# A change to a kernel

A Trainium2 kernel in Tile. Each change is traced through the code before it is run; then its result is given, and at the end why.

## The inputs

From the reference program:

~~~python
D_MODEL = 1024
BATCH = 1
SEQ = 256
DEPTH = 4
N_MIXERS = 3
HEAD_DIM = 64
RMS_EPS = 1e-6
NSA_HEADS = 16
NSA_GROUPS = 4
NSA_REP = NSA_HEADS // NSA_GROUPS
NSA_KV = NSA_GROUPS * HEAD_DIM
CMP_BLOCK = 32
CMP_STRIDE = 16
CMP_HIDDEN = 256
SLC_BLOCK = 64
SLC_TOPK = 16
WINDOW = 512
WIN_QBLOCK = 128
NSA_Q_CHUNK = 64
NSA_IN = NSA_HEADS * HEAD_DIM + 6 * NSA_KV + 3 * NSA_HEADS
NSA_SPLITS = [NSA_HEADS * HEAD_DIM + i * NSA_KV for i in range(7)]
MOBA_HEADS = 16
MOBA_BLOCK = 256
MOBA_TOPK = 3
MOBA_Q_CHUNK = 32
CONV_WIDTH = 3
D_FF = -(-8 * D_MODEL // (3 * 256)) * 256
kernel_name = "hybrid_nsa_moba_shortconv_trunk"
_drawn_inputs = setup_inputs
def setup_inputs(seed: int = 0) -> dict:
    key = jax.random.key(seed)
    ks = jax.random.split(key, 20)
    f32 = jnp.float32
    n_a = (DEPTH + 2) // 3
    n_b = (DEPTH + 1) // 3
    n_c = DEPTH // 3
    def w(k, shape, fan_in):
        return jax.random.normal(k, shape, f32) * (fan_in ** -0.5)
    def gain(k, shape):
        return 1.0 + 0.02 * jax.random.normal(k, shape, f32)
    return {
        "x": jax.random.normal(ks[0], (BATCH, SEQ, D_MODEL), f32),
        "norm_mix": gain(ks[1], (DEPTH, D_MODEL)),
        "norm_ffn": gain(ks[2], (DEPTH, D_MODEL)),
        "norm_final": gain(ks[3], (D_MODEL,)),
        "ffn_w_gate": w(ks[4], (DEPTH, D_MODEL, D_FF), D_MODEL),
        "ffn_w_up": w(ks[5], (DEPTH, D_MODEL, D_FF), D_MODEL),
        "ffn_w_down": w(ks[6], (DEPTH, D_FF, D_MODEL), D_FF),
        "nsa_w_in": w(ks[7], (n_a, D_MODEL, NSA_IN), D_MODEL),
        "nsa_w_out": w(ks[8], (n_a, NSA_HEADS * HEAD_DIM, D_MODEL), NSA_HEADS * HEAD_DIM),
        "nsa_cmp_pos_k": 0.1 * jax.random.normal(ks[9], (n_a, CMP_BLOCK, HEAD_DIM), f32),
        "nsa_cmp_pos_v": 0.1 * jax.random.normal(ks[10], (n_a, CMP_BLOCK, HEAD_DIM), f32),
        "nsa_cmp_k_w1": w(ks[11], (n_a, CMP_BLOCK * HEAD_DIM, CMP_HIDDEN), CMP_BLOCK * HEAD_DIM),
        "nsa_cmp_k_w2": w(ks[12], (n_a, CMP_HIDDEN, HEAD_DIM), CMP_HIDDEN),
        "nsa_cmp_v_w1": w(ks[13], (n_a, CMP_BLOCK * HEAD_DIM, CMP_HIDDEN), CMP_BLOCK * HEAD_DIM),
        "nsa_cmp_v_w2": w(ks[14], (n_a, CMP_HIDDEN, HEAD_DIM), CMP_HIDDEN),
        "moba_w_in": w(ks[15], (n_b, D_MODEL, 3 * MOBA_HEADS * HEAD_DIM), D_MODEL),
        "moba_w_out": w(ks[16], (n_b, MOBA_HEADS * HEAD_DIM, D_MODEL), MOBA_HEADS * HEAD_DIM),
        "conv_w_in": w(ks[17], (n_c, D_MODEL, 3 * D_MODEL), D_MODEL),
        "conv_w": w(ks[18], (n_c, CONV_WIDTH, D_MODEL), CONV_WIDTH),
        "conv_w_out": w(ks[19], (n_c, D_MODEL, D_MODEL), D_MODEL),
    }
def setup_inputs(seed=0):
    import zlib
    import numpy as np
    out = dict(_drawn_inputs(seed))
    spreads = {}
    factors = {'norm_final': 3.001, 'nsa_cmp_pos_k': 6.399}
    for name, (base, spread) in spreads.items():
        noise = np.random.default_rng([zlib.crc32(name.encode()), seed]).standard_normal(out[name].shape)
        drawn = base * np.exp(spread * noise) if base else spread * noise
        out[name] = __import__('jax').numpy.asarray(drawn.astype(out[name].dtype))
    for name, factor in factors.items():
        out[name] = (out[name] * factor).astype(out[name].dtype)
    return out
~~~

## The kernel

This version passes the check below.

~~~python
from contextlib import ExitStack
import numpy as np
import concourse.bass as bass
import concourse.tile as tile
from concourse import mybir
from concourse.masks import make_identity
F32 = mybir.dt.float32
F32R = mybir.dt.float32r
AF = mybir.ActivationFunctionType
OP = mybir.AluOpType
AX = mybir.AxisListType
PSUM = bass.MemoryType.PSUM
P = 128
D = 1024
S = 256
KT = D // P
NT = S // P
DFF = 2816
FT = DFF // P
DH = 64
EPS = 1e-6
QSCALE = 0.125
NEG = -3.0e38
PART = 8
LAYERS = range(4)
AHEAD = 5
RAW_BUFS = 4
W_BUFS = 5
PR_BUFS = 4
FF_BUFS = 24
ROW_BUFS = 7
PT_BUFS = 5
PS_BUFS = {"A": 4, "B": 3, "C": 1}
NSA_ORDER = ("A K0 q K3 F q F K1 F q F E G K2 q C c0 s D q s T t0 V q s T P q P s T P q T s "
             "c1 s P T t1 s P T s P T P T P").split()
MOBA_ORDER = ("V0 k k V1 q q k k s s q q T s k q s P T k T P q s P T q q P T k s T k s P s P T T P P").split()
LO = {"V": "vp", "q": "vp", "nsa_out": "p", "moba_out": "vvvp", "G": "vvp", "K": "vp", "A": "vp", "moba_q": "p", "moba_V": "vp", "moba_k": "vvvp"}
HI = {"q": "aav", "A": "aav", "G": "aav", "K": "av", "nsa_out": "a", "moba_out": "v", "moba_k": "avv", "moba_V": "aav", "moba_q": "avv", "V": "a"}
OUT_BANKS = "AAAB"
CMP_BANK = "B"
GELU = "vector"
CONE = "vector"
NPAIR = 8
NCMP = 15
TANH_C = 0.7978845608028654
class Kernel:
    def __init__(self, ctx, tc, ap):
        self.tc, self.nc, self.ap = tc, tc.nc, ap
        self.const = ctx.enter_context(tc.tile_pool(name="const", bufs=1))
        self.wp = ctx.enter_context(tc.tile_pool(name="wp", bufs=3))
        self.work = ctx.enter_context(tc.tile_pool(name="work", bufs=2))
        self.ps = ctx.enter_context(tc.tile_pool(name="ps", bufs=2, space=PSUM))
        self.pos = 0
        self.raw = {}
        self.parts = {}
        self.nblk = ap["w"].shape[0]
        self.names = [step for step, name, _, c in stream()
                      for _ in range(len(c) // P * (FT if name == "ffn_w_down" else 4 if step == "F" else KT))][::PART]
        self.n = 0
    def uid(self, s):
        self.n += 1
        return f"{s}_{self.n}"
    def sb(self, shape, tag, dt=F32, bufs=2):
        return self.work.tile(shape, dt, tag=tag, name=self.uid(tag), bufs=bufs)
    def ff(self, shape, dt=F32R):
        return self.work.tile(shape, dt, tag="ff", name=self.uid("ff"), bufs=FF_BUFS)
    def row(self):
        return self.sb([P, S], "row", bufs=ROW_BUFS)
    def bank(self, tag):
        return self.ps.tile([P, 512], F32, tag=tag, name=self.uid("ps" + tag), bufs=PS_BUFS[tag])
    def load_part(self, q, cut=1):
        t = self.wp.tile([P, PART * P], F32, tag="raw", name=f"raw{q}", bufs=RAW_BUFS)
        n = PART * P // cut
        for i in range(cut):
            self.nc.sync.dma_start(t[:, i * n:(i + 1) * n], self.ap["w"][q, :, i * n:(i + 1) * n])
        self.raw[q] = t
    def split_part(self, q):
        nc = self.nc
        if self.names[q] == "F":
            t = self.wp.tile([P, PART * P], F32, tag="whi", name=f"wf{q}", bufs=W_BUFS)
            nc.sync.dma_start(t, self.ap["w"][q])
            self.parts[q] = (t, t)
            return
        if q not in self.raw:
            self.load_part(q)
        src = self.raw.pop(q)
        hi = self.wp.tile([P, PART * P], F32R, tag="whi", name=f"whi{q}", bufs=W_BUFS)
        lo = self.wp.tile([P, PART * P], F32R, tag="wlo", name=f"wlo{q}", bufs=W_BUFS)
        lo_eng, hi_eng = (e.get(self.names[q], d) for e, d in ((LO, "v"), (HI, "a")))
        eng = {"p": nc.gpsimd, "v": nc.vector}[lo_eng[q % len(lo_eng)]]
        copy = {"a": nc.scalar.copy, "v": nc.vector.tensor_copy}[hi_eng[q % len(hi_eng)]]
        n = PART * P // (2 if q < 4 else 1)
        for o in range(0, PART * P, n):
            c = slice(o, o + n)
            copy(hi[:, c], src[:, c])
            eng.tensor_tensor(out=lo[:, c], in0=src[:, c], in1=hi[:, c].bitcast(F32), op=OP.subtract)
        self.parts[q] = (hi, lo)
    def take(self, n=1):
        q, o = divmod(self.pos, PART)
        assert o + n <= PART
        for x in range(q, min(q + AHEAD, self.nblk)):
            if x not in self.parts:
                self.split_part(x)
        self.pos += n
        hi, lo = self.parts[q]
        return hi[:, o * P:(o + n) * P], lo[:, o * P:(o + n) * P]
    def mm3(self, out, wt, act, first, last):
        mm = self.nc.tensor.matmul
        mm(out, wt[0], act[0], start=first, stop=False)
        mm(out, wt[0], act[1], start=False, stop=False)
        mm(out, wt[1], act[0], start=False, stop=last)
    def group(self, outs, acts):
        n = len(acts)
        for k, a in enumerate(acts):
            if k == n - 1 and self.sums is None:
                self.rms_sums()
            for o in outs:
                self.mm3(o, self.take(), (a[:, 0, :], a[:, 1, :]), k == 0, k == n - 1)
    def split(self, dst, src):
        self.nc.scalar.copy(dst[:, 0], src)
        self.nc.vector.tensor_tensor(out=dst[:, 1], in0=src, in1=dst[:, 0].bitcast(F32), op=OP.subtract)
    def prep(self, k, norm):
        nc = self.nc
        h = self.h[k]
        g = self.gain[:, norm, k:k + 1]
        if k == 0:
            self.at = [None] * KT
            self.scaled_rows = []
            self.ssq = None
        if norm < 8:
            a = self.work.tile([P, 2, S], F32R, tag="at", name=self.uid("at"), bufs=8)
            nc.vector.tensor_scalar(a[:, 0, :], h, g, None, op0=OP.mult)
            nc.vector.scalar_tensor_tensor(a[:, 1, :], h, g, a[:, 0, :].bitcast(F32), op0=OP.mult, op1=OP.subtract)
            self.at[k] = a
        else:
            hg = self.row()
            nc.vector.tensor_scalar(hg, h, g, None, op0=OP.mult)
            self.scaled_rows.append(hg)
        if k == 0:
            self.ssq = self.sb([P, S], "ssq", bufs=1)
            nc.scalar.activation(self.ssq, h, AF.Square)
            return
        sq = self.row()
        nc.scalar.activation(sq, h, AF.Square)
        if k < KT - 1:
            nc.gpsimd.tensor_tensor(out=self.ssq, in0=self.ssq, in1=sq, op=OP.add)
        else:
            self.sq = sq
    def turn_rows(self, k):
        if k == 0:
            self.turned = [[self.bank(c) for _ in range(NT)] for c in "AB"]
        for t in range(NT):
            c = slice(k % 4 * P, (k % 4 + 1) * P)
            self.nc.tensor.transpose(self.turned[k // 4][t][:, c], self.scaled_rows[k][:, t * P:(t + 1) * P],
                                     self.ident)
    def rms_sums(self):
        nc = self.nc
        pt = self.sums = self.bank("C" if self.norm == 8 else "B")
        for t in range(NT):
            c = slice(t * P, (t + 1) * P)
            nc.tensor.matmul(pt[:, t:t + 1], self.ssq[:, c], self.ones, start=True, stop=False)
            nc.tensor.matmul(pt[:, t:t + 1], self.sq[:, c], self.ones, start=False, stop=True)
    def rms_tokens(self):
        nc = self.nc
        v = self.sb([P, NT], "var")
        nc.vector.tensor_scalar(v, self.sums[:, :NT], 1.0 / D, EPS, op0=OP.mult, op1=OP.add)
        self.rstd = self.sb([P, NT], "rstd")
        nc.gpsimd.tensor_tensor(out=self.rstd, in0=v, in1=self.mhalf, op=OP.pow)
    def rms_rows(self):
        nc = self.nc
        pb = self.bank("B")
        for t in range(NT):
            nc.tensor.transpose(pb[:, t * P:(t + 1) * P], self.rstd[:, t:t + 1].to_broadcast([P, P]), self.ident)
        self.rb = self.sb([P, S], "rb", bufs=1)
        nc.vector.tensor_copy(self.rb, pb[:, :S])
    def begin(self, norm):
        self.norm, self.sums, self.rstd, self.rb = norm, None, None, None
        self.late = []
        return self.at
    def project(self, puts, at):
        ps = [self.bank("AABB"[i])[:, :S] for i in range(len(puts))]
        self.group(ps, at)
        self.late += zip(puts, ps)
        if self.rstd is None:
            self.rms_tokens()
            return
        if self.rb is None:
            self.rms_rows()
        for put, p in self.late:
            put(p)
        self.late = []
    def out_proj(self, acts, norm):
        m = 0
        for n in (4, 1, 1, 1, 1):
            ps = [self.bank(OUT_BANKS[i])[:, :S] for i in range(n)]
            self.group(ps, acts)
            for i, p in enumerate(ps):
                h = self.h[m + i]
                self.nc.vector.tensor_tensor(out=h, in0=p, in1=h, op=OP.add)
            for i in range(n):
                self.prep(m + i, norm)
            if norm == 8:
                for k in range(max(m - 4, 0), m + n - 4):
                    self.turn_rows(k)
            m += n
    def ffn(self, norm):
        nc = self.nc
        hs, at = [], self.begin(norm)
        def act(gu):
            sg, hf = self.row(), self.row()
            nc.scalar.activation(sg, gu[:, 0, :], AF.Silu)
            nc.vector.tensor_tensor(out=hf, in0=sg, in1=gu[:, 1, :], op=OP.mult)
            h2 = self.ff([P, 2, S])
            self.split(h2, hf)
            hs.append(h2)
        def products():
            p = self.bank("A").rearrange("p (a s) -> p a s", a=2)
            self.group([p[:, 0, :]], at)
            self.group([p[:, 1, :]], at)
            return p
        ps = [self.bank(c)[:, :S] for c in "AABB"]
        self.group(ps, at)
        self.rms_tokens()
        p = products()
        self.rms_rows()
        for f in range(2):
            gu = self.sb([P, 2, S], "gu")
            for i in range(2):
                nc.vector.tensor_tensor(out=gu[:, i, :], in0=ps[2 * f + i], in1=self.rb, op=OP.mult)
            act(gu)
        for f in range(2, FT):
            p = p if f == 2 else products()
            gu = self.sb([P, 2, S], "gu")
            nc.vector.tensor_tensor(out=gu, in0=p, in1=self.rb[:, None, :].to_broadcast([P, 2, S]), op=OP.mult)
            act(gu)
        self.out_proj(hs, norm + 1)
    def scaled(self, p):
        f = self.row()
        self.nc.vector.tensor_tensor(out=f, in0=p, in1=self.rb, op=OP.mult)
        return f
    def values(self, at, put):
        ws = [self.take(4) for _ in range(KT)]
        ps = [self.bank("A") for _ in range(NT)]
        mm = self.nc.tensor.matmul
        for k, a in enumerate(at):
            if k == KT - 1 and self.sums is None:
                self.rms_sums()
            for t, p in enumerate(ps):
                s = slice(t * P, (t + 1) * P)
                mm(p, a[:, 0, s], ws[k][0], start=(k == 0), stop=False)
                mm(p, a[:, 0, s], ws[k][1], start=False, stop=False)
                mm(p, a[:, 1, s], ws[k][0], start=False, stop=(k == KT - 1))
        if self.rstd is None:
            self.rms_tokens()
        for t, p in enumerate(ps):
            put(t, p)
    def softmax(self, cols, gates):
        nc = self.nc
        pr = self.sb([P, 3 * S], "pr", bufs=PR_BUFS)
        mn = self.sb([P, 4], "mn", bufs=3)
        den = self.sb([P, 4], "den", bufs=3)
        rc = self.sb([P, 4], "rc", bufs=3)
        for j, (src, c) in enumerate(cols):
            n = c.stop - c.start
            nc.vector.tensor_tensor_reduce(pr[:, c], src, self.mask[:, S - n:], -QSCALE, 3.0e38, OP.add, OP.min,
                                           mn[:, j:j + 1])
        for j, (src, c) in enumerate(cols):
            nc.scalar.activation(pr[:, c], pr[:, c], AF.Exp, bias=mn[:, j:j + 1],
                                 scale=-1.0, accum_out=den[:, j:j + 1])
        nc.vector.reciprocal(rc, den)
        for j, (src, c) in enumerate(cols):
            nc.gpsimd.tensor_scalar(pr[:, c], pr[:, c], rc[:, j:j + 1], gates[j], op0=OP.mult, op1=OP.mult)
        return pr
    def steps(self, order, does):
        n = {}
        for step in order:
            k = step[0]
            n[k] = int(step[1:]) if step[1:] else n.get(k, -1) + 1
            does[k](n[k])
    def put_keys(self, dst, p):
        nc = self.nc
        f = self.scaled(p)
        for i in range(2):
            r = slice(i * DH, (i + 1) * DH)
            nc.scalar.copy(dst[r, 0, i, :], f[r])
            nc.vector.tensor_tensor(out=dst[r, 1, i, :], in0=f[r], in1=dst[r, 0, i, :].bitcast(F32), op=OP.subtract)
    def pad_keys(self):
        for kt in self.keys:
            for a in range(2):
                self.nc.gpsimd.memset(kt[(1 - a) * DH:(2 - a) * DH, :, a, :].bitcast(F32), 0.0)
    def moba(self, norm):
        nc, at = self.nc, self.begin(norm)
        mm = nc.tensor.matmul
        v = [[], []]
        def put_values(t, p):
            r = self.rstd[:, t:t + 1]
            for c in range(2):
                x = self.ff([P, 2, S])
                src = p[:, c * S:(c + 1) * S]
                nc.scalar.activation(x[:, 0, :], src, AF.Identity, scale=r)
                nc.vector.scalar_tensor_tensor(x[:, 1, :], src, r, x[:, 0, :].bitcast(F32), op0=OP.mult,
                                               op1=OP.subtract)
                v[t].append(x)
        qs, outs, prs, pend = [], [], [], []
        def project_k(p):
            self.project([lambda x: self.put_keys(self.keys[p % 4], x)], at)
        def project_q(p):
            q = self.ff([P, 2, S])
            self.project([lambda x: self.split(q, self.scaled(x))], at)
            qs.append(q)
        def scores(p):
            q, kt = qs[p], self.keys[p % 4]
            s = []
            for t in range(NT):
                n = (t + 1) * P
                o = self.bank("A")[:, :2 * n].rearrange("p (a s) -> p a s", a=2)
                c = slice(t * P, (t + 1) * P)
                mm(o, q[:, 0, c], kt[:, 0, :, :n], start=True, stop=False)
                mm(o, q[:, 1, c], kt[:, 0, :, :n], start=False, stop=False)
                mm(o, q[:, 0, c], kt[:, 1, :, :n], start=False, stop=True)
                s.append(o)
            cols = [(s[t][:, i], slice((t + i) * S if t else i * P, (t + i + 1) * S if t else (i + 1) * P))
                    for t in range(NT) for i in range(2)]
            prs.append(self.softmax(cols, [1.0] * 4))
        def turn(p):
            pr = prs[p]
            b0, b1 = self.bank("B"), self.bank("B")
            for i in range(2):
                nc.tensor.transpose(b0[:, i * S:i * S + P], pr[:, i * P:(i + 1) * P], self.ident)
                o = (1 + i) * S
                nc.tensor.transpose(b0[:, i * S + P:(i + 1) * S], pr[:, o:o + P], self.ident)
                nc.tensor.transpose(b1[:, i * P:(i + 1) * P], pr[:, o + P:o + S], self.ident)
            t0 = self.sb([P, 2, 512], "pt", F32R, bufs=PT_BUFS)
            t1 = self.sb([P, 2, S], "pt", F32R, bufs=PT_BUFS)
            self.split(t0, b0)
            self.split(t1, b1[:, :S])
            pend.append((t0, t1))
        def weigh(p):
            t0, t1 = pend[p]
            o = self.bank("C")
            c = slice((p % 2) * P, (p % 2 + 1) * P)
            v0, v1 = ([v[t][p // 2][:, i, c] for i in range(2)] for t in range(2))
            self.mm3(o, v0, (t0[:, 0], t0[:, 1]), True, False)
            x = [t1[:, i].rearrange("p (a s) -> p a s", a=2) for i in range(2)]
            self.mm3(o.rearrange("p (a s) -> p a s", a=2)[:, :, P:], v1, x, False, True)
            d = self.ff([P, 2, S])
            for i in range(2):
                r = slice(i * DH, (i + 1) * DH)
                src = o[r, i * S:(i + 1) * S]
                nc.scalar.copy(d[r, 0, :], src)
                nc.vector.tensor_tensor(out=d[r, 1, :], in0=src, in1=d[r, 0, :].bitcast(F32), op=OP.subtract)
            outs.append(d)
        self.steps(MOBA_ORDER, {"V": lambda _: self.values(at, put_values), "k": project_k, "q": project_q,
                                "s": scores, "T": turn, "P": weigh})
        self.out_proj(outs, norm + 1)
    def nsa(self, j, norm):
        nc, at = self.nc, self.begin(norm)
        mm = nc.tensor.matmul
        w2 = self.sb([P, 2, 2, P], "w2", bufs=1)
        nc.sync.dma_start(w2, self.ap["w2"][j])
        pos = self.sb([P, 2, 16], "pos", bufs=1)
        nc.sync.dma_start(pos, self.ap["cpos"][j])
        xs = [self.sb([P, 656], "pt", bufs=PT_BUFS) for _ in range(2)]
        for a in range(2):
            nc.gpsimd.memset(xs[a][:, 512:], 0.0)
            x = xs[a][:, 512:640].rearrange("p (r c) -> p r c", c=16)
            for i in range(2):
                nc.vector.tensor_copy(x[:, :, i], pos[:, a, 8 * i:8 * i + 8])
        def put_raw(a, gp):
            def put(p):
                f = self.scaled(p)
                for i in range(2):
                    src = f[i * DH:(i + 1) * DH].rearrange("p (c r i) -> p i r c", i=2, r=8)
                    o = (2 * gp + i) * P
                    dst = xs[a][:, o:o + P].rearrange("p (r c) -> p r c", c=16)
                    nc.vector.tensor_copy(dst[:DH], src[:, 0])
                    nc.scalar.copy(dst[DH:], src[:, 1])
            return put
        def project_raw(_):
            self.project([put_raw(a, gp) for a in range(2) for gp in range(2)], at)
        def put_keys(b, gp):
            def put(p):
                f = self.scaled(p)
                for i in range(2):
                    kk = self.keys[2 * gp + i]
                    r, o = slice(i * DH, (i + 1) * DH), slice((1 - i) * DH, (2 - i) * DH)
                    nc.scalar.copy(kk[r, 0, b, :], f[r])
                    nc.scalar.copy(kk[o, 0, b, :], f[r])
                    for eng, d in ((nc.vector, r), (nc.gpsimd, o)):
                        eng.tensor_tensor(out=kk[d, 1, b, :], in0=f[r], in1=kk[r, 0, b, :].bitcast(F32),
                                          op=OP.subtract)
            return put
        gates = self.sb([P, NT, 48], "gates", bufs=1)
        def put_gates(p):
            f = self.scaled(p)
            pg = self.bank("B")
            for t in range(NT):
                nc.tensor.transpose(pg[:, t * P:(t + 1) * P], f[:, t * P:(t + 1) * P], self.ident)
            nc.scalar.activation(gates, pg[:, :S].rearrange("p (t c) -> p t c", t=NT)[:, :, 80:], AF.Exp, scale=-1.0)
            nc.vector.tensor_scalar(gates, gates, 1.0, None, op0=OP.add)
            nc.vector.reciprocal(gates, gates)
        qs = []
        def project_q(_):
            q = self.ff([P, 2, S])
            def put(p):
                f = self.scaled(p)
                for i in range(2):
                    r, o = slice(i * DH, (i + 1) * DH), slice((1 - i) * DH, (2 - i) * DH)
                    nc.scalar.copy(q[r, i, :], f[r])
                    nc.vector.tensor_tensor(out=q[o, i, :], in0=f[r], in1=q[r, i, :].bitcast(F32), op=OP.subtract)
            self.project([put], at)
            qs.append(q)
        hidden, vc, zk = [], [], self.zk
        pc = []
        def compress(n):
            if n == 0:
                pc.append(self.bank("B")[:, :320].rearrange("p (n c) -> p n c", n=4))
            for jj in range(4 * n, 4 * n + 4):
                w = self.take(4)[0]
                for i in range(4):
                    a, hf = divmod(i, 2)
                    x = xs[a]
                    src = bass.AP(tensor=x.tensor, offset=x.offset + jj % 8 * 16 + jj // 8,
                                  ap=[list(x.ap[0]), [P, 5], [1, 16]])
                    mm(pc[0][:, 2 * hf + a], w[:, i * P:(i + 1) * P], src, start=(jj == 0 and i == 0),
                       stop=(jj == 15), skip_group_check=True)
        def activate(_):
            eng = getattr(nc, GELU)
            p4 = pc[0]
            pb = self.sb([P, 4], "pb", bufs=1)
            nc.vector.tensor_copy(pb, p4[:, :, 64])
            x, ht = self.row(), self.row()
            x4 = x.rearrange("p (n c) -> p n c", n=4)
            nc.vector.tensor_tensor(out=x4, in0=p4[:, :, :64], in1=pb[:, :, None].to_broadcast([P, 4, DH]), op=OP.add)
            nc.scalar.activation(ht, x, AF.Square)
            eng.tensor_scalar(ht, ht, 0.044715, 1.0, op0=OP.mult, op1=OP.add)
            eng.tensor_tensor(out=ht, in0=ht, in1=x, op=OP.mult)
            nc.scalar.activation(ht, ht, AF.Tanh, scale=TANH_C)
            eng.tensor_scalar(ht, ht, 1.0, 0.5, op0=OP.add, op1=OP.mult)
            eng.tensor_tensor(out=x, in0=ht, in1=x, op=OP.mult)
            hidden.append(x.rearrange("p (i c) -> p i c", i=2))
        def compress_keys(_):
            gt = hidden[0]
            pk = self.bank("B")
            for i in range(2):
                mm(pk[:, :DH], w2[:, 0, i, :], gt[:, i, :DH], start=(i == 0), stop=(i == 1))
            src = pk[:, :DH].rearrange("p (g c) -> p g c", g=4)
            nc.scalar.copy(zk[:, :, 112:128], src)
            nc.vector.tensor_tensor(out=zk[:, :, 240:256], in0=src, in1=zk[:, :, 112:128].bitcast(F32), op=OP.subtract)
        def compress_values(_):
            gt = hidden[0]
            pv = self.bank("B")
            reps = []
            for g in range(4):
                rep = self.row().rearrange("p (i a c) -> p i a c", i=2, c=16)
                c = slice(DH + g * 16, DH + g * 16 + 16)
                nc.vector.tensor_copy(rep, gt[:, :, None, c].to_broadcast([P, 2, 8, 16]))
                reps.append(rep)
                x = self.ff([P, 4, P])
                nc.gpsimd.memset(x.bitcast(F32), 0.0)
                vc.append(x)
            for g in range(4):
                for i in range(2):
                    mm(pv[:, g * P:(g + 1) * P], reps[g][:, i].rearrange("p a c -> p (a c)"), w2[:, 1, i, :],
                       start=(i == 0), stop=(i == 1))
            for g in range(4):
                x, o = vc[g], g * P
                for r in range(4):
                    rows = slice(r * 32, (r + 1) * 32)
                    nc.scalar.copy(x[rows, r, :DH], pv[rows, o:o + DH])
                    nc.vector.tensor_tensor(out=x[rows, r, DH:], in0=pv[rows, o + DH:o + P],
                                            in1=x[rows, r, :DH].bitcast(F32), op=OP.subtract)
        ptc = self.sb([P, 4, S], "ptc", F32R, bufs=1)
        phs = []
        def compressed(gp):
            p = self.bank(CMP_BANK)
            for i in range(8):
                q = qs[4 * gp + i // 2][:, i % 2, :]
                for n, c in enumerate((112, 240)):
                    mm(p[:, :S], zk[:, 2 * gp + i // 4, c - 16 * i:c - 16 * i + P], q, start=(i == 0 and n == 0),
                       stop=(i == 7 and n == 1))
            sc = self.row()
            nc.scalar.copy(sc, p[:, :S])
            pq = self.bank(CMP_BANK)
            for t in range(NT):
                nc.tensor.transpose(pq[:, t * P:(t + 1) * P], sc[:, t * P:(t + 1) * P], self.ident)
            pc = self.row()
            p3 = pc.rearrange("p (h c) -> p h c", c=16)
            nc.vector.tensor_tensor(out=pc, in0=pq[:, :S], in1=self.cneg, op=OP.add)
            mx = self.sb([P, 16], "cmx")
            bc = mx[:, :, None].to_broadcast([P, 16, 16])
            nc.vector.tensor_reduce(out=mx, in_=p3, op=OP.max, axis=AX.X)
            nc.vector.tensor_tensor(out=p3, in0=p3, in1=bc, op=OP.subtract)
            nc.scalar.activation(pc, pc, AF.Exp, scale=QSCALE)
            getattr(nc, CONE).tensor_tensor(out=pc, in0=pc, in1=self.cone, op=OP.mult)
            nc.vector.tensor_reduce(out=mx, in_=p3, op=OP.add, axis=AX.X)
            nc.vector.tensor_scalar(mx, mx, 1e-30, None, op0=OP.max)
            nc.vector.reciprocal(mx, mx)
            m2 = mx.rearrange("p (t h) -> p t h", t=NT)
            nc.vector.tensor_tensor(out=m2, in0=m2, in1=gates[:, :, 8 * gp:8 * gp + 8], op=OP.mult)
            nc.vector.tensor_tensor(out=p3, in0=p3, in1=bc, op=OP.mult)
            ph = self.sb([P, 16, 2, 16], "ph", F32R, bufs=1)
            nc.scalar.copy(ph[:, :, 0, :], p3)
            nc.vector.tensor_tensor(out=ph[:, :, 1, :], in0=p3, in1=ph[:, :, 0, :].bitcast(F32), op=OP.subtract)
            phs.append(ph)
        def turn_compressed(gp):
            ph = phs[gp]
            pf = ph.bitcast(F32).rearrange("p (t g r) i c -> p t g (r i c)", t=NT, g=2)
            pt = self.bank(CMP_BANK)
            for g in range(2):
                for t in range(NT):
                    nc.tensor.transpose(pt[:, g * S + t * P:g * S + (t + 1) * P], pf[:, t, g, :], self.ident)
            nc.scalar.copy(ptc[:, 2 * gp:2 * gp + 2, :], pt.rearrange("p (g s) -> p g s", g=2))
        v = [[], []]
        def put_values(t, p):
            r = self.rstd[:, t:t + 1]
            for b in range(2):
                v[t].append([])
                for gp in range(2):
                    x = self.ff([P, 2, 3, DH])
                    o = b * S + gp * P
                    src = p[:, o:o + P].rearrange("p (g d) -> p g d", g=2)
                    nc.scalar.activation(x[:, :, 0::2, :], src[:, :, None, :].to_broadcast([P, 2, 2, DH]),
                                         AF.Identity, scale=r)
                    nc.vector.scalar_tensor_tensor(x[:, :, 1, :], src, r, x[:, :, 0, :].bitcast(F32), op0=OP.mult,
                                                   op1=OP.subtract)
                    v[t][b].append(x.rearrange("p g i d -> p g (i d)"))
        def scores(p):
            kk = self.keys[p // 2]
            s0 = self.bank("A").rearrange("p (i b s) -> p i b s", i=2, b=2)
            s1 = [self.bank("A").rearrange("p (b s) -> p b s", b=2) for _ in range(2)]
            for i in range(2):
                for n in range(2):
                    mm(s0[:, i], qs[p][:, i, :P], kk[:, n, :, :P], start=(n == 0), stop=(n == 1))
            for i in range(2):
                for n in range(2):
                    mm(s1[i], qs[p][:, i, P:], kk[:, n], start=(n == 0), stop=(n == 1))
            prs.append([])
            for i in range(2):
                cols = [(s0[:, i, b], slice(b * P, (b + 1) * P)) for b in range(2)]
                cols += [(s1[i][:, b], slice((1 + b) * S, (2 + b) * S)) for b in range(2)]
                h = 2 * p + i
                g = [gates[:, t, 16 * (b + 1) + h:16 * (b + 1) + h + 1] for t in range(2) for b in range(2)]
                prs[p].append(self.softmax(cols, g))
        prs, pend, outs = [], [], []
        def turn(p):
            b0, b1 = [self.bank("B") for _ in range(2)], self.bank("B")
            for i, pr in enumerate(prs[p]):
                for b in range(2):
                    c = (1 + b) * S
                    nc.tensor.transpose(b0[b][:, i * S:i * S + P], pr[:, b * P:(b + 1) * P], self.ident)
                    nc.tensor.transpose(b0[b][:, i * S + P:(i + 1) * S], pr[:, c:c + P], self.ident)
                    nc.tensor.transpose(b1[:, b * S + i * P:b * S + (i + 1) * P], pr[:, c + P:c + S], self.ident)
            t0 = []
            for b in range(2):
                x = self.sb([P, 2, 512], "pt", F32R, bufs=PT_BUFS)
                self.split(x, b0[b])
                t0.append(x)
            t1 = self.sb([P, 2, 512], "pt", F32R, bufs=PT_BUFS)
            self.split(t1, b1)
            pend.append((t0, t1))
        def weigh(p):
            g, (t0, t1) = p // 2, pend[p]
            o = self.bank("C")
            o3 = o.rearrange("p (i s) -> p i s", i=2)
            for b in range(2):
                for n in range(2):
                    c = slice(n * DH, n * DH + P)
                    mm(o, v[0][b][g // 2][:, g % 2, c], t0[b][:, n], start=(b == 0 and n == 0), stop=False)
            for b in range(2):
                for n in range(2):
                    c = slice(n * DH, n * DH + P)
                    x = t1[:, n, b * S:(b + 1) * S].rearrange("p (i s) -> p i s", i=2)
                    mm(o3[:, :, P:], v[1][b][g // 2][:, g % 2, c], x, start=False, stop=False)
            for i in range(2):
                mm(o3[:, i], vc[g][:, 2 * (p % 2) + i, :], ptc[:, g, :], start=False, stop=(i == 1))
            low = self.sb([P, 2, S], "gu")
            nc.scalar.copy(low[DH:], o3[DH:])
            f = self.row()
            for i in range(2):
                nc.vector.tensor_tensor(out=f[i * DH:(i + 1) * DH], in0=o3[:DH, i], in1=low[DH:, i], op=OP.add)
            d = self.ff([P, 2, S])
            self.split(d, f)
            outs.append(d)
        def project_keys(i):
            self.project([put_keys(i // 2, i % 2)], at)
        self.steps(NSA_ORDER, {
            "A": project_raw, "K": project_keys, "G": lambda _: self.project([put_gates], at),
            "F": compress, "E": activate, "C": compress_keys, "D": compress_values, "q": project_q,
            "c": compressed, "s": scores,
            "V": lambda _: self.values(at, put_values), "t": turn_compressed, "T": turn, "P": weigh})
        self.out_proj(outs, norm + 1)
    def conv(self, norm):
        nc, at = self.nc, self.begin(norm)
        outs = []
        def puts(c):
            cg, y = self.row(), self.row()
            zt = self.sb([P, 2 * S], "gu")
            nc.gpsimd.memset(zt[:, :2], 0.0)
            z = zt[:, 2:S + 2]
            def put_c(x):
                nc.vector.tensor_tensor(out=cg, in0=x, in1=self.rb, op=OP.mult)
                nc.gpsimd.tensor_tensor(out=cg, in0=cg, in1=self.rb, op=OP.mult)
            def put_u(x):
                nc.vector.tensor_tensor(out=z, in0=x, in1=cg, op=OP.mult)
                cw = self.cw
                nc.vector.tensor_scalar(y, z, cw[:, c, 2:3], None, op0=OP.mult)
                nc.vector.scalar_tensor_tensor(y, zt[:, 1:S + 1], cw[:, c, 1:2], y, op0=OP.mult, op1=OP.add)
                nc.vector.scalar_tensor_tensor(y, zt[:, 0:S], cw[:, c, 0:1], y, op0=OP.mult, op1=OP.add)
                nc.gpsimd.tensor_tensor(out=y, in0=y, in1=self.rb, op=OP.mult)
            def put_b(x):
                f = self.row()
                nc.vector.tensor_tensor(out=f, in0=x, in1=y, op=OP.mult)
                d = self.ff([P, 2, S])
                self.split(d, f)
                outs.append(d)
            return put_c, put_u, put_b
        for c in range(KT):
            if c == 0:
                self.project(puts(c), at)
            else:
                for put in puts(c):
                    self.project([put], at)
        self.out_proj(outs, norm + 1)
    def run(self):
        nc, const, ap = self.nc, self.const, self.ap
        self.gain = const.tile([P, 9, KT], F32, tag="gain", name="gain")
        nc.scalar.dma_start(self.gain, ap["gain"])
        self.h = []
        x = const.tile([P, KT, S], F32, tag="h", name="h")
        for k in range(KT):
            self.h.append(x[:, k, :])
        n = PART * P // 2
        for k in range(0, KT, 2):
            nc.sync.dma_start(x[:, k:k + 2, :], ap["xt"][:, k:k + 2, :])
            q = k // 4
            if k % 4 == 0:
                self.raw[q] = self.wp.tile([P, PART * P], F32, tag="raw", name=f"raw{q}", bufs=RAW_BUFS)
            c = slice(k % 4 // 2 * n, (k % 4 // 2 + 1) * n)
            nc.sync.dma_start(self.raw[q][:, c], ap["w"][q, :, c])
        for q in range(2, RAW_BUFS):
            self.load_part(q)
        def load(name, shape):
            t = const.tile(shape, F32, tag=name, name=name)
            nc.sync.dma_start(t, ap[name])
            return t
        self.mask = load("mask", [P, S])
        self.cneg = load("cneg", [P, S])
        self.cone = load("cone", [P, S])
        self.cw = load("cw", [P, KT, 3])
        self.ident = const.tile([P, P], F32, tag="ident", name="ident")
        make_identity(nc, self.ident)
        self.ones = const.tile([P, 1], F32, tag="ones", name="ones")
        nc.vector.memset(self.ones, 1.0)
        warm = const.tile([P, 1], F32, tag="warm", name="warm")
        nc.scalar.activation(warm, self.ones, AF.Exp)
        self.mhalf = const.tile([P, NT], F32, tag="mhalf", name="mhalf")
        nc.vector.memset(self.mhalf, -0.5)
        self.keys = [const.tile([P, 2, 2, S], F32R, tag=f"keys{i}", name=f"keys{i}") for i in range(4)]
        self.zk = const.tile([P, 4, 368], F32R, tag="zk", name="zk")
        nc.gpsimd.memset(self.zk.bitcast(F32), 0.0)
        for k in range(KT):
            self.prep(k, 0)
        for i in LAYERS:
            if i % 3 == 0:
                self.nsa(i // 3, 2 * i)
            elif i % 3 == 1:
                self.moba(2 * i)
            else:
                self.conv(2 * i)
            if i == 0:
                self.pad_keys()
            self.ffn(2 * i + 1)
        self.begin(8)
        for k in range(4, KT - 1):
            self.turn_rows(k)
        self.rms_sums()
        self.turn_rows(KT - 1)
        self.rms_tokens()
        for t in range(NT):
            for hf in range(2):
                o = self.ff([P, 512], F32)
                src, r = self.turned[hf][t], self.rstd[:, t:t + 1]
                if hf:
                    nc.scalar.activation(o, src, AF.Identity, scale=r)
                else:
                    nc.vector.tensor_scalar(o, src, r, None, op0=OP.mult)
                nc.sync.dma_start(ap["out"][t * P:(t + 1) * P, hf * 512:(hf + 1) * 512], o)
        assert self.pos == self.nblk * PART
def wide_tiles(w, cols):
    k, n = w.shape[0] // P, len(cols) // P
    return w[:, cols].reshape(k, P, n, P).transpose(0, 2, 1, 3).reshape(k * n, P, P)
def stream():
    r = lambda a, n: np.arange(a, a + n)
    out = lambda w, j, step: [(step, w, j, r(0, 512))] + [(step, w, j, r(m * P, P)) for m in range(4, KT)]
    s = []
    for i in LAYERS:
        j = i // 3
        n = {}
        if i % 3 == 0:
            for step in NSA_ORDER:
                k = step[0]
                n[k] = m = int(step[1:]) if step[1:] else n.get(k, -1) + 1
                cols = {"A": r(1024, 512), "K": r(1536 + m // 2 * 512 + m % 2 * P, P), "G": r(2480, P),
                        "V": np.concatenate([r(1792, 256), r(2304, 256)]), "q": r(m * P, P)}.get(k)
                if k == "F":
                    s.append((k, "nsa_cmp_w1", j, r(m * 512, 512)))
                elif cols is not None:
                    s.append((k, "nsa_w_in", j, cols))
            s += out("nsa_w_out", j, "nsa_out")
        elif i % 3 == 1:
            for step in MOBA_ORDER:
                k = step[0]
                n[k] = m = int(step[1:]) if step[1:] else n.get(k, -1) + 1
                cols = {"V": r(2048 + m * 512, 512), "k": r(1024 + m * P, P), "q": r(m * P, P)}.get(k)
                if cols is not None:
                    s.append(("moba_" + k, "moba_w_in", j, cols))
            s += out("moba_w_out", j, "moba_out")
        else:
            s.append(("conv", "conv_w_in", j, np.concatenate([r(b, P) for b in (1024, 2048, 0)])))
            for c in range(1, KT):
                s += [("conv", "conv_w_in", j, r(b + c * P, P)) for b in (1024, 2048, 0)]
            s += out("conv_w_out", j, "conv_out")
        s.append(("ffn", "ffn_gate_up", i, np.concatenate([r(c, P) for c in (0, DFF, P, DFF + P)])))
        for f in range(2, FT):
            s += [("ffn", "ffn_gate_up", i, r(b + f * P, P)) for b in (0, DFF)]
        s += out("ffn_w_down", i, "down")
    return s
def tiles(x):
    x = dict(x)
    x["ffn_gate_up"] = np.concatenate([x["ffn_w_gate"], x["ffn_w_up"]], axis=2)
    x["nsa_cmp_w1"] = np.concatenate([x["nsa_cmp_k_w1"], x["nsa_cmp_v_w1"]], axis=2)
    ts = []
    for step, name, j, c in stream():
        w = x[name][j]
        ts.append(wide_tiles(w[c], np.arange(512)) if step == "F" else wide_tiles(w, c))
    t = np.concatenate(ts)
    assert t.shape[0] % PART == 0
    return np.ascontiguousarray(t.reshape(-1, PART, P, P).transpose(0, 2, 1, 3)).reshape(-1, P, PART * P)
def layout(x):
    t = np.arange(S)
    own = np.where(np.arange(P)[:, None] >= np.arange(P)[None, :], 0.0, NEG)
    mask = np.concatenate([np.zeros((P, P)), own], axis=1).astype(np.float32)
    ends = np.arange(16) * 16 + 31
    ok = (ends[None, :] <= t[:, None]) & (np.arange(16) < NCMP)[None, :]
    ok = np.broadcast_to(ok.reshape(NT, P, 1, 16), (NT, P, 8, 16)).transpose(1, 0, 2, 3).reshape(P, S)
    gain = np.concatenate([np.stack([x["norm_mix"], x["norm_ffn"]], axis=1).reshape(8, D), x["norm_final"][None]])
    w2k = np.stack([x["nsa_cmp_k_w2"], x["nsa_cmp_k_w2"]], axis=2).reshape(2, 2, P, P)
    w2v = np.stack([x["nsa_cmp_v_w2"], x["nsa_cmp_v_w2"]], axis=2).reshape(2, 2, P, P)
    cpos = np.stack([x["nsa_cmp_pos_k"], x["nsa_cmp_pos_v"]], axis=1)
    return {
        "w": tiles(x),
        "xt": x["x"][0].T.reshape(KT, P, S).transpose(1, 0, 2),
        "gain": gain.reshape(9, KT, P).transpose(2, 0, 1),
        "mask": mask,
        "cneg": np.where(ok, 0.0, NEG).astype(np.float32),
        "cone": ok.astype(np.float32),
        "w2": np.stack([w2k, w2v], axis=1).transpose(0, 3, 1, 2, 4),
        "cpos": cpos.reshape(2, 2, 16, 2, DH).transpose(0, 3, 4, 1, 2).reshape(2, P, 2, 16),
        "cw": x["conv_w"][0].reshape(3, KT, P).transpose(2, 1, 0),
    }
def kernel(**inputs):
    import concourse.bacc as bacc
    from concourse.bass_utils import run_bass_kernel_spmd
    nc = bacc.Bacc("TRN2", target_bir_lowering=False, num_devices=1)
    arrays, ap = {}, {}
    for name, a in layout({k: np.asarray(v) for k, v in inputs.items()}).items():
        a = np.ascontiguousarray(a)
        arrays[f"in_{name}"] = a
        ap[name] = nc.dram_tensor(f"in_{name}", a.shape, mybir.dt.from_np(a.dtype), kind="ExternalInput").ap()
    ap["out"] = nc.dram_tensor("out", (S, D), F32, kind="ExternalOutput").ap()
    with tile.TileContext(nc) as tc, ExitStack() as ctx:
        Kernel(ctx, tc, ap).run()
    r = run_bass_kernel_spmd(nc, [arrays], core_ids=[0])
    return np.ascontiguousarray(r.results[0]["out"]).reshape(1, S, D)
~~~

## The check

Each version is built for the chip and then run in the instruction-level simulator with its race detector on. The run must end, and the outputs must be finite and agree with the reference within bounds. A version can fail by a data race, a semaphore race, a deadlock, NaN or inf, wrong values, a read of memory that it has not written, or a refusal by the build. The simulator fills memory that was never written with NaN and refuses most reads of bytes that still belong to an earlier tile. Tile gives a tile its slot at its first write; tiles of one tag take their slots in the order in which the code first writes them, while other ready work may be reordered; a deadlock over slots is found when the kernel is built. The race detector takes semaphore waits and drains, with what follows from them, as order. Queue order serves between TensorE's matmuls and transposes, except in the row-tile case below; on another engine it does not order a compute instruction's write after an earlier compute instruction's read, whatever the distance. It also counts as data races, when nothing orders them, two engines on one PSUM bank and 32-partition quadrant, reads included; two matmuls from different row tiles of one tiling mode into one bank and quadrant; and two Pool instructions in which different Q7 cores both read or both write the same 16 partitions, the cores being counted from each operand's start partition. A wait on an engine's compute instruction covers its earlier compute instructions. Most reads of SBUF or PSUM bytes last written under another tensor's name are refused, padding included.

## Change 1, to the kernel above

~~~diff
--- before.py
+++ after.py
@@ -109,6 +109,23 @@
         mm(out, wt[0], act[0], start=first, stop=False)
         mm(out, wt[0], act[1], start=False, stop=False)
         mm(out, wt[1], act[0], start=False, stop=last)
+    def group_wide(self, outs, acts):
+        mm = self.nc.tensor.matmul
+        m, n = len(outs), len(acts)
+        todo = [(k, o) for k in range(n) for o in range(m)]
+        while todo:
+            size = min(PART - self.pos % PART, len(todo))
+            run = [(k, o, self.take()) for k, o in todo[:size]]
+            todo = todo[size:]
+            if not todo and self.sums is None:
+                self.rms_sums()
+            def high(of):
+                for k, o, w in of:
+                    mm(outs[o], w[0], acts[k].rearrange("p i s -> p (i s)"), start=(k == 0), stop=(k == n - 1))
+            high(x for x in run if x[0] < n - 1)
+            for k, o, w in run:
+                mm(outs[o][:, :S], w[1], acts[k][:, 0, :], start=False, stop=False)
+            high(x for x in run if x[0] == n - 1)
     def group(self, outs, acts):
         n = len(acts)
         for k, a in enumerate(acts):
@@ -192,47 +209,63 @@
     def out_proj(self, acts, norm):
         m = 0
         for n in (4, 1, 1, 1, 1):
-            ps = [self.bank(OUT_BANKS[i])[:, :S] for i in range(n)]
-            self.group(ps, acts)
+            ps = [self.bank(OUT_BANKS[i]) for i in range(n)]
+            self.group_wide(ps, acts)
             for i, p in enumerate(ps):
                 h = self.h[m + i]
-                self.nc.vector.tensor_tensor(out=h, in0=p, in1=h, op=OP.add)
+                self.nc.vector.tensor_tensor(out=h, in0=p[:, :S], in1=h, op=OP.add)
+                self.nc.vector.tensor_tensor(out=h, in0=p[:, S:], in1=h, op=OP.add)
             for i in range(n):
                 self.prep(m + i, norm)
             if norm == 8:
                 for k in range(max(m - 4, 0), m + n - 4):
                     self.turn_rows(k)
             m += n
+    def normed(self, k, norm):
+        nc = self.nc
+        if k % 2 == 0:
+            self.pair = self.sb([P, 2, 2, S], "pt", F32R, bufs=PT_BUFS)
+        a, x = self.pair[:, k % 2], self.row()
+        nc.vector.scalar_tensor_tensor(x, self.h[k], self.gain[:, norm, k:k + 1], self.rb, op0=OP.mult, op1=OP.mult)
+        self.split(a, x)
+        return a
     def ffn(self, norm):
         nc = self.nc
-        hs, at = [], self.begin(norm)
-        def act(gu):
+        hs, at, final = [], self.begin(norm), []
+        def half(dst, p, scale):
+            nc.scalar.copy(dst, p[:, S:])
+            nc.vector.tensor_tensor(out=dst, in0=p[:, :S], in1=dst, op=OP.add)
+            if scale:
+                nc.vector.tensor_tensor(out=dst, in0=dst, in1=self.rb, op=OP.mult)
+        def act(pg, pu, scale):
+            gu = self.sb([P, 2, S], "gu")
             sg, hf = self.row(), self.row()
+            half(gu[:, 0, :], pg, scale)
             nc.scalar.activation(sg, gu[:, 0, :], AF.Silu)
+            half(gu[:, 1, :], pu, scale)
             nc.vector.tensor_tensor(out=hf, in0=sg, in1=gu[:, 1, :], op=OP.mult)
             h2 = self.ff([P, 2, S])
             self.split(h2, hf)
             hs.append(h2)
-        def products():
-            p = self.bank("A").rearrange("p (a s) -> p a s", a=2)
-            self.group([p[:, 0, :]], at)
-            self.group([p[:, 1, :]], at)
+        def products(a):
+            p = [self.bank("A") for _ in range(2)]
+            for o in p:
+                self.group_wide([o], a)
             return p
-        ps = [self.bank(c)[:, :S] for c in "AABB"]
-        self.group(ps, at)
+        ps = [self.bank(c) for c in "AABB"]
+        self.group_wide(ps, at)
         self.rms_tokens()
-        p = products()
+        p = products(at)
         self.rms_rows()
         for f in range(2):
-            gu = self.sb([P, 2, S], "gu")
-            for i in range(2):
-                nc.vector.tensor_tensor(out=gu[:, i, :], in0=ps[2 * f + i], in1=self.rb, op=OP.mult)
-            act(gu)
+            act(ps[2 * f], ps[2 * f + 1], True)
         for f in range(2, FT):
-            p = p if f == 2 else products()
-            gu = self.sb([P, 2, S], "gu")
-            nc.vector.tensor_tensor(out=gu, in0=p, in1=self.rb[:, None, :].to_broadcast([P, 2, S]), op=OP.mult)
-            act(gu)
+            late = len(final) < KT
+            if f > 2:
+                p = products(at if late else final)
+            act(*p, late)
+            if late:
+                final += [self.normed(len(final) + i, norm) for i in range(2)]
         self.out_proj(hs, norm + 1)
     def scaled(self, p):
         f = self.row()
~~~

### Trace

1. Hunks in order.
- `group_wide` is new. It takes up to one part of weights per run, and issues a 512-column high matmul per (k, o) plus a 256-column low matmul into the left half of the same bank.
- `out_proj` uses whole banks and adds both halves into `h`.
- `normed` is new. It uses tag "pt" for a `[P, 2, 2, S]` F32R pair and tag "row" for `x`.
- `ffn`: `half` and `act` read two banks. `products` takes two A banks instead of one. From f = 6 the activations are `final`, with no `rb` scaling.

2. Arithmetic of `group_wide`. The old `mm3` gave hi·a0 + hi·a1 + lo·a0. `acts[k].rearrange("p i s -> p (i s)")` puts a0 in columns 0..255 and a1 in 256..511, so the high matmul leaves hi·a0 on the left and hi·a1 on the right. `w[1], acts[k][:, 0, :]` adds lo·a0 on the left. Left plus right equals the old sum, and both consumers add the halves. The output is 512 fp32, exactly one bank, which is the limit the Trainium skill's PSUM page sets for one matmul. The operands are F32R on both sides with K = 128.

3. Accumulation flags: can a low matmul land before its bank has been started, or after its stop?
- First ffn group, m = 4, n = 8, on an aligned part: run 1 holds k = 0 and 1 for o = 0..3. Eight highs come first, four with `start=(k == 0)`, then eight lows. Each low follows its bank's start.
- A middle run holds k = 2, 3: highs, then lows, no flags.
- The last run holds k = 6, 7: highs for k = 6, all eight lows, then the k = 7 highs with stop.
- If the position is unaligned, a run may end inside k = 7. Each (7, o) still has its low before its own high in that run, and every earlier k came before it.
- For `out_proj` in ffn, n = 22, one output: runs of at most 8, with k = 0 high first and k = 21 high last.

Each bank has one group only, so no `first_mm` can clear another group's bits. The start covers all 512 columns and the low adds where the bit is set. TensorE completes matmuls in program order, and all of them use the full array, so no row-tile conflict arises. The flags hold.

4. Weight order and slots. `todo` lists k outermost and o inside, as `group` did. `products` consumes the eight gate tiles, then the eight up tiles, matching `for b in (0, DFF)`. The run size `PART - self.pos % PART` keeps one run inside one part. At the first take of part q, `split_part` reaches q + 4. With five `whi` slots that needs the slot of part q − 1, whose matmuls were all emitted by the previous run. Taking eight tiles before their matmuls therefore leaves no later reader in the way. No cycle there.

5. `rms_sums`. In `group_wide` it is called when `not todo and self.sums is None`, before the last run's matmuls. In ffn the B banks are first written as `ps[2]`, `ps[3]`, then `sums`: three of three. `rms_rows` then takes a fourth B tile. Is there a deadlock? `self.rms_tokens()` is emitted earlier and is the last reader of `sums`, so that slot frees without `rb`. It reads only columns 0 and 1, both written. In every `out_proj`, `sums` is already set by that phase's first projection; norm 8 has its own call in `run`. This closes.

6. A banks. `ps[0]`, `ps[1]`, then two from `products(at)` fill four of four. `rms_rows` uses B, so `rb` does not wait for A. At f = 0 `act` drains `ps[0]`, `ps[1]`; f = 1 drains the B pair; f = 2 drains the first products. At f = 3 two new A tiles take the slots of `ps[0]`, `ps[1]`, whose readers are already emitted. From then on two pairs alternate. `out_proj` asks for AAAB after f = 21's reads are emitted. For norm 8, `turn_rows(0)` first writes two A tiles, and the single projections cycle through the other two. Counts are the same as before in that part.

7. `half` and PSUM collision. `nc.scalar.copy(dst, p[:, S:])` is ACT reading a bank that DVE then reads with `in0=p[:, :S], in1=dst`. Could the two overlap in one bank, which the Trainium skill's PSUM page says raises `PSUM_COLLISION` even for two reads? DVE's input `dst` is ACT's output, so the semaphore on that read-after-write orders the pair. Meanwhile ACT may read `pu`, a different bank. Each DVE instruction has one PSUM input. In `out_proj` both reads are on DVE, chained through `h`.

8. Values in `act`. Gate is summed, multiplied by `rb` when `scale` is set, then Silu goes to `sg`; up is handled likewise; the product goes to `hf`. For f = 0, `ps[0]` and `ps[1]` are gate 0 and up 0, by column order `(0, DFF, P, DFF + P)`; f = 1 uses `ps[2]`, `ps[3]`. `gu` is fully written before it is read.

9. `normed` and the switch.
- f = 2: `final` is empty, `late` true, `p` came from `at`, scaled. Then `normed(0)` and `normed(1)`; `len(final)` does not move inside the comprehension.
- f = 3, 4, 5 produce k = 2,3, then 4,5, then 6,7. `late` is evaluated before the growth, so f = 5 still uses `at` with scaling.
- f = 6: `len(final)` is 8, `products(final)`, no scaling.

The value is h·gain·rb. `at` was prepared with the same gain row, since the mixer calls `out_proj(outs, norm + 1)` and ffn begins with that number. `rb` holds each token's factor on every partition. `h` is unchanged until ffn's own `out_proj`, emitted later.

10. Is a half of a pair read unwritten? `self.pair[:, k % 2]` gives `[P, 2, S]`; `split` writes `dst[:, 0]` and `dst[:, 1]`, both whole. Its flattened 512 elements are contiguous. Both halves are F32R from a rounding write, as `at` tiles are.

11. Slots of "pt". A pair is 2·2·256·4 = 4 KiB, equal to the existing `[P, 2, 512]` tiles, so no space is added. Four pairs live at once against five slots. Tiles of the mixer's `turn` had their last reader in `weigh`, emitted before ffn; the next mixer's "pt" tiles come after f = 21. `row` takes one extra tile per `normed`, read at once by `split`. `rb` with one buffer is last read at f = 5, and the next phase writes it later. No slot cycle appears.

12. Weighing. The riskiest new access is the pair of reads of one bank by ACT and DVE in `half`; `in1=dst` closes it. Next is the four-of-four use of A before `rb` exists, closed by `rms_rows` drawing B after `sums` is drained. Summation order changes only at rounding level. No fault is established; the forecast is a pass.

Verdict before the run: it passes the check (chance of passing: 92 in 100).

### Result

The version passed the check. It also gave the right result on a Trainium2 chip.

## Why change 1 passed

A near version read memory that it had not written, or went out of bounds:

~~~text
RuntimeError: Attempt to read data for psum tensor psA_289_2027 (id: 92) accessed memory that's potentially conflicting with
  - psA_244_1756 (line 70, 
~~~

From that version to this one:

~~~diff
--- before.py
+++ after.py
@@ -116,17 +116,15 @@
         while todo:
             size = min(PART - self.pos % PART, len(todo))
-            run, todo = todo[:size], todo[size:]
-            if run[-1][0] == n - 1 and self.sums is None:
+            run = [(k, o, self.take()) for k, o in todo[:size]]
+            todo = todo[size:]
+            if not todo and self.sums is None:
                 self.rms_sums()
-            ws = [self.take() for _ in run]
-            def high(stop):
-                for (k, o), w in zip(run, ws):
-                    mm(outs[o], w[0], acts[k].rearrange("p i s -> p (i s)"), start=(k == 0), stop=stop and k == n - 1)
-            if todo:
-                high(False)
-            for (k, o), w in zip(run, ws):
+            def high(of):
+                for k, o, w in of:
+                    mm(outs[o], w[0], acts[k].rearrange("p i s -> p (i s)"), start=(k == 0), stop=(k == n - 1))
+            high(x for x in run if x[0] < n - 1)
+            for k, o, w in run:
                 mm(outs[o][:, :S], w[1], acts[k][:, 0, :], start=False, stop=False)
-            if not todo:
-                high(True)
+            high(x for x in run if x[0] == n - 1)
     def group(self, outs, acts):
         n = len(acts)
~~~

The easiest place to break is a group that fits in one run. With `m` = 1, `n` = 8 and an aligned position, which `products` and the single-output calls of the attention and conv `out_proj` produce, `size` is 8 and `todo` is empty at once, so the first run is also the last.

`high(x for x in run if x[0] < n - 1)` then issues k = 0..6, the first with `start=True`. The eight lows follow with `start=False`, and the k = 7 high comes last with `stop`.

The near version issued highs early only `if todo:`. In a one-run group the lows went first, into a bank no matmul of that tile had started. A `start=False` matmul adds where the written-bit is set, so it reads old data: psA_289_2027 met bytes of psA_244_1756. The message does not name the call, but the counter in `uid` does: counted through the code, 289 is the first single-output bank of layer 0's `out_proj`, and 244 is the last bank "A" that `scores` asked for, whose slot it takes.

The deciding rule comes from the Trainium skill's PSUM page: a group whose first matmul lacks `first_mm` accumulates onto whatever is in PSUM where an earlier matmul left the bit set. In that near version the later k = 0 high with `start=True` would also have overwritten the low products on a chip (not run). The old `mm3` was safe because its first matmul carried `start=first`.

The trace in hindsight. Step 3 decided it, by asking whether a low matmul can land before its bank is started. Its worked cases were `m` = 4 with `n` = 8, and `n` = 22 with one output. It left out `m` = 1 with `n` = 8, where k = 0 and k = 7 share one run; there the order is seven highs, eight lows, one high, so its finding still holds. The result settles the slot questions of steps 4, 5, 6 and 11 for this build, and the ACT and DVE reads of step 7 for the detector. No step rested on left-out lines.

To carry over. When the matmuls of a PSUM accumulation group are reordered in chunks, trace the shortest group, where the first and last chunk are the same, and check that the matmul with `start` still comes before every other matmul of that group.
